# A change to a kernel

A Trainium2 kernel in raw Bass. Each change is traced through the code before it is run; then its result is given, and at the end why.

## The inputs

From the reference program:

~~~python
D_MODEL = 1024
BATCH = 1
SEQ = 256
DEPTH = 1
DEC_BATCH = 8
DEC_SEQ = 16
PAST_LEN = 128
CHUNK = 64
HEAD_DIM = 64
H_A = 8
H_B = 8
D_A = H_A * 2 * HEAD_DIM
D_B = H_B * HEAD_DIM
BAND_CHUNKS = 8
REL_CLIP = 128
Q_BLOCK = 128
SPLITS = [D_A, 2 * D_A, 3 * D_A, 3 * D_A + D_B, 3 * D_A + 2 * D_B, 3 * D_A + 3 * D_B,
          3 * D_A + 3 * D_B + D_MODEL]
N_IN = 3 * D_A + 3 * D_B + 2 * D_MODEL
N_EXPERTS = 64
TOP_K = 8
N_GROUP = 8
TOPK_GROUP = 4
D_EXPERT = 256
ROUTED_SCALE = 2.5
EXPERT_BLOCK = 256
ALPHA = (2 * DEPTH) ** 0.25
BETA = (8 * DEPTH) ** -0.25
LN_EPS = 1e-5
NEG = -1e30
kernel_name = "streaming_diffattn_chunkband_moe_step"
~~~

The reference program's inputs, by name, type and shape:

~~~text
x_prompt: float32 [1, 256, 1024]
x_sample: float32 [8, 16, 1024]
cache_k_diff: float32 [1, 8, 128, 8, 2, 64]
cache_v_diff: float32 [1, 8, 128, 8, 128]
cache_k_band: float32 [1, 8, 128, 8, 64]
cache_v_band: float32 [1, 8, 128, 8, 64]
c_prompt: float32 [1, 1024]
c_sample: float32 [8, 1024]
w_ada: float32 [1, 1024, 6144]
b_ada: float32 [1, 6144]
w_in: float32 [1, 1024, 6656]
b_in: float32 [1, 6656]
lambda_q1: float32 [1, 64]
lambda_k1: float32 [1, 64]
lambda_q2: float32 [1, 64]
lambda_k2: float32 [1, 64]
subln_g: float32 [1, 128]
rel_bias: float32 [1, 8, 257]
p_a: float32 [1, 1024, 1024]
p_b: float32 [1, 512, 1024]
w_out: float32 [1, 1024, 1024]
ln1_g: float32 [1, 1024]
ln1_b: float32 [1, 1024]
w_router: float32 [1, 1024, 64]
e_bias: float32 [1, 64]
w1: float32 [1, 64, 1024, 256]
w3: float32 [1, 64, 1024, 256]
w2: float32 [1, 64, 256, 1024]
ws1: float32 [1, 1024, 256]
ws3: float32 [1, 1024, 256]
ws2: float32 [1, 256, 1024]
ln2_g: float32 [1, 1024]
ln2_b: float32 [1, 1024]
~~~

## The kernel

This version passes the check below. Parts that the changes do not touch are left out, as marked.

~~~python
from contextlib import ExitStack
import concourse.bass as bass
import concourse.mybir as mybir
import numpy as np
ALU = mybir.AluOpType
ACT = mybir.ActivationFunctionType
AX = mybir.AxisListType
F32 = mybir.dt.float32
F16 = mybir.dt.float16
I32 = mybir.dt.int32
U32 = mybir.dt.uint32
F32R = mybir.dt.float32r
P = 128
D = 1024
# ... lines 15 to 18 left out
TOK = NT * P
# ... lines 20 to 26 left out
CW = 512
E, TOPK, NG, TOPG, F = 64, 8, 8, 4, 256
SLOTS = 64
BASE = 32
PAIRS = E // 2
XB = E + (TOK * TOPK - E * (BASE + 1)) // SLOTS
NBLK = PAIRS + XB
# ... lines 34 to 38 left out
PW = 2
# ... lines 40 to 44 left out
def layer_norm(dve, link, ln, out, x):
# ... lines 46 to 51 left out
    dve.wait_ge(ln.rstd_done, ln.count)
# ... lines 53 to 56 left out
    ln.power, ln.count = t.power, 0
# ... lines 58 to 63 left out
def make_link(eng, sem):
    count = [0]
    def link(ins):
        count[0] += 1
        ins.then_inc(sem, 1)
        eng.wait_ge(sem, count[0])
# ... lines 70 to 73 left out
def conditioning(nc, t, constants):
    PS = t.PS
    with ExitStack() as ctx:
        sb = lambda n, s, d=F32: ctx.enter_context(nc.sbuf_tensor(n, s, d))
        sem = t.phase_semaphore
# ... lines 79 to 93 left out
        silu_done, ct_mm, ct_zero, ct_done = sem("silu_done"), sem("ct_mm"), sem("ct_zero"), sem("ct_done")
# ... lines 95 to 99 left out
        def _(sp):
            sp.dma_start(c_rows[0:1, :], t.c_prompt).then_inc(c_in, 16)
            sp.dma_start(c_rows[1:NC, :], t.c_sample).then_inc(c_in, 16)
            for j in range(4):
                src = t.b_ada.rearrange("l (c j n) -> l j c n", j=4, n=P)[:, j, 0:NA]
                sp.dma_start(b_q[32 * j:32 * j + 32], src.to_broadcast([32, NA, P])).then_inc(bada_in, 16)
# ... lines 106 to 123 left out
        def _(act):
            act.wait_ge(c_in, 32)
            act.activation(c_rows[:, :], c_rows[:, :], ACT.Silu).then_inc(silu_done, 1)
            constants.scalar(act)
            for n in range(6):
                act.wait_ge(ut_mm, n + 1)
                tile, half = n // 2, n % 2
# ... lines 131 to 133 left out
        def _(dve):
# ... lines 135 to 152 left out
            for n in range(6):
                dve.wait_ge(ut_hi, n + 1)
                tile, half = n // 2, n % 2
# ... lines 156 to 164 left out
        def _(pe):
            pe.wait_ge(t.ident_done, 2)
            pe.wait_ge(silu_done, 1)
# ... lines 168 to 179 left out
            for n in range(6):
                tile, half = n // 2, n % 2
# ... lines 182 to 187 left out
def projection_in(nc, t, constants):
    PS = t.PS
    with ExitStack() as ctx:
        sb = lambda n, s, d=F32: ctx.enter_context(nc.sbuf_tensor(n, s, d))
        sem = t.phase_semaphore
# ... lines 193 to 230 left out
        def _(sp):
# ... lines 232 to 234 left out
            for c in range(NCH):
                if c not in QC:
# ... lines 237 to 239 left out
                    sp.dma_start(b_row[:, b % 2], t.b_in[:, CW * c:CW * c + CW].to_broadcast([P, CW])).then_inc(brow_in[b % 2], 16)
                if c < NA:
# ... lines 242 to 246 left out
                    for j in range(4):
                        sp.dma_start(b_q[32 * j:32 * j + 32, c % 2], t.b_ada[:, CW * (A0 + c) + P * j:CW * (A0 + c) + P * j + P].to_broadcast([32, P])).then_inc(ada_in, 16)
# ... lines 249 to 329 left out
        def _(act):
            k_done = [0]
            def hi_part(i):
                if i < 2 * NCH:
# ... lines 334 to 336 left out
                    act.copy(w_hi[:, i % 2].rearrange("p k n -> p (k n)"), t.raw[:, i % 2].rearrange("p k n -> p (k n)")).then_inc(hi_done, 1)
# ... lines 338 to 346 left out
            for c in range(NCH):
                hi_part(2 * c + 1)
                hi_part(2 * c + 2)
                for n in of_chunk[c]:
                    i = jobs[n][1]
                    if c in QC:
                        act.wait_ge(z_mm, n + 1)
                        u = QC[c] + i
                        act.activation(t.qT[:, u], PS[:, n % 5, 0:TOK], ACT.Identity, bias=b_col[:, u:u + 1]).then_inc(z_ev_act, 1)
# ... lines 356 to 366 left out
        def _(dve):
# ... lines 368 to 378 left out
            for c in range(NCH):
# ... lines 380 to 389 left out
                for n in of_chunk[c]:
                    i = jobs[n][1]
                    dve.wait_ge(z_mm, n + 1)
                    if c in GC:
# ... lines 394 to 398 left out
                        dve.sem_inc(z_ev_dve, 1)
# ... lines 400 to 404 left out
def attention_constants(t, sb, sb_early):
    sem = t.phase_semaphore
# ... lines 407 to 424 left out
    PS = t.PS
# ... lines 426 to 428 left out
    def sync_early(sp):
        sp.dma_start(table[:, :], t.rel_bias[0]).then_inc(table_in, 16)
        for i, v in enumerate((t.lq1, t.lk1, t.lq2, t.lk2)):
            sp.dma_start(lamv[:, i], v.to_broadcast([P, HD])).then_inc(lam_in, 16)
        sp.dma_start(t.sub_g[:, :], t.subln_g.to_broadcast([P, 2 * HD])).then_inc(g_in, 16)
# ... lines 434 to 461 left out
        link = make_link(dve, dve_step)
# ... lines 463 to 515 left out
def attention_prompt(nc, t):
    PS = t.PS
    GR = [(tile, g) for tile in range(2) for g in range(6)]
    with ExitStack() as ctx:
        sb = lambda n, s, d=F32: ctx.enter_context(nc.sbuf_tensor(n, s, d))
        sem = t.phase_semaphore
# ... lines 522 to 549 left out
        def _(pe):
            def scores(n):
# ... lines 552 to 555 left out
                for hh in range(2):
                    for j in range(2):
                        rows, u = heads(g, j, hh)
# ... lines 559 to 612 left out
        def _(dve):
# ... lines 614 to 653 left out
            def normalise(tile):
# ... lines 655 to 658 left out
                dve.tensor_tensor(o3, o3, t.sub_g[:, :].unsqueeze(1).to_broadcast([P, HA, P]), ALU.mult).then_inc(o_norm, 1)
# ... lines 660 to 671 left out
        def _(act):
            def out_turned(tile):
                for n, b in enumerate((0, 1, 2) if tile == 0 else (2, 0, 1)):
                    act.wait_ge(ot_mm, 3 * tile + n + 1)
                    dst = t.oaT[:, 4 * b:4 * b + 4] if b < 2 else t.obT[:, :]
                    act.copy(dst[:, :, P * tile:P * tile + P], PS[:, 5 + n * tile].rearrange("p (k q) -> p k q", k=4)).then_inc(ot_ev, 1)
            for n in range(len(GR) + 2):
# ... lines 679 to 696 left out
                if n >= 2:
# ... lines 698 to 700 left out
                    act.copy(dst, PS[:, 4, 0:256]).then_inc(o_done, 1)
# ... lines 702 to 704 left out
def attention_sample(nc, t):
    PS = t.PS
    SW = PAST + NF
    with ExitStack() as ctx:
        sb = lambda n, s, d=F32: ctx.enter_context(nc.sbuf_tensor(n, s, d))
        sem = t.phase_semaphore
# ... lines 711 to 749 left out
        def _(pe):
# ... lines 751 to 759 left out
            def scores(b):
# ... lines 761 to 764 left out
                for g in range(3):
                    for i in range(4):
                        u = 4 * g + i
                        rows = slice(32 * i, 32 * i + 32)
# ... lines 769 to 821 left out
        def _(act):
            def keys(b):
                for g in range(3):
# ... lines 825 to 828 left out
                    act.copy(kcT[:, 4 * g:4 * g + 4].rearrange("p u s -> p (u s)"), PS[:, n % 2]).then_inc(kct_ev, 1)
# ... lines 830 to 838 left out
            for b in range(NSEQ):
# ... lines 840 to 842 left out
                act.copy(PT[:, :, :].rearrange("p m s -> p (m s)"), PS[:, 3:5].rearrange("p b x -> p (b x)")[:, 0:6 * P]).then_inc(pt_ev, 1)
# ... lines 844 to 847 left out
            for n in range(2):
# ... lines 849 to 851 left out
                for b in range(4):
                    for j in range(2):
                        rows = slice(64 * j, 64 * j + 64)
                        ins = act.copy(ob[rows, b], src[rows, b, :, j])
                ins.then_inc(sot_ev, 1)
            for n in range(2):
                act.wait_ge(join_mm, n + 1)
                act.copy(On[:, 4 * n:4 * n + 4].rearrange("p b e -> p (b e)"), PS[:, 2 + n]).then_inc(join_ev, 1)
# ... lines 860 to 864 left out
        def _(dve):
# ... lines 866 to 868 left out
            def queries(b):
                if b >= 2:
                    dve.wait_ge(ssc_mm, b - 1)
                for j in range(2):
                    rows = slice(64 * j, 64 * j + 64)
                    ins = dve.tensor_copy(qbd[rows, b % 2, :, NF * j:NF * j + NF], t.qT[rows, :, 256 + NF * b:256 + NF * b + NF])
# ... lines 875 to 888 left out
            for b in range(NSEQ):
# ... lines 890 to 897 left out
                dve.tensor_tensor(Os[:, :, b], PS[:, 5, 0:3 * P].rearrange("p (g e) -> p g e", g=3),
                                  sums[:, b % 2].unsqueeze(2).to_broadcast([P, 3, P]), ALU.mult).then_inc(os_done, 1)
# ... lines 900 to 904 left out
            link(dve.tensor_tensor(On[:, :, :], On[:, :, :], sss[:, :].unsqueeze(2).to_broadcast([P, NSEQ, P]), ALU.mult))
            dve.tensor_tensor(On[:, :, :], On[:, :, :], t.sub_g[:, :].unsqueeze(1).to_broadcast([P, NSEQ, P]),
                              ALU.mult).then_inc(on_done, 1)
def projection_out(nc, t):
    PS = t.PS
    with ExitStack() as ctx:
        sb = lambda n, s, d=F32: ctx.enter_context(nc.sbuf_tensor(n, s, d))
        sem = t.phase_semaphore
        M = sb("M", [P, NT, D])
        MT = sb("MT", [P, KD, TOK])
        U2 = sb("U2", [P, NT, D])
        Wa = sb("Wa", [P, 2, KD, CW])
        Wb = sb("Wb", [P, 2, DB // P, CW])
        G = sb("gates_sb", [P, NT, 2, CW])
        gated = sb("gated", [P, 2, CW])
        gate1, shift2, scale2 = sb("gate1", [P, 2, D]), sb("shift2", [P, 2, D]), sb("scale2", [P, 2, D])
        ln1 = sb("ln1", [P, 2, D])
# ... lines 922 to 930 left out
        block = ctx.enter_context(nc.Block())
        jobs = [(c, n) for c in range(2) for n in range(NT)]
        @block.sync
        def _(sp):
# ... lines 935 to 938 left out
            for c in range(2):
                cols = slice(CW * c, CW * c + CW)
# ... lines 941 to 950 left out
            sp.dma_start(ln1[:, 0], t.ln1_g.to_broadcast([P, D])).then_inc(vec_in, 16)
            sp.dma_start(ln1[:, 1], t.ln1_b.to_broadcast([P, D])).then_inc(vec_in, 16)
# ... lines 953 to 962 left out
            for n in range(NT):
                sp.wait_ge(u2_done, n + 1)
                sp.dma_start(t.h_dram[P * n:P * n + P], U2[:, n]).then_inc(u2_out, 16)
            sp.wait_ge(u2_out, 16 * NT)
        @block.tensor
        def _(pe):
# ... lines 969 to 982 left out
            def turn(n):
                pe.wait_ge(m_ev, NT + 1 + n)
                for half in range(2):
                    j = 2 * n + half
                    if j >= 2:
                        pe.wait_ge(mt_ev, j - 1)
                    for k in range(4):
                        mm = pe.transpose(PS[:, 4 + j % 2, P * k:P * k + P], M[:, n, P * (4 * half + k):P * (4 * half + k) + P], t.ident[:, :])
# ... lines 991 to 1003 left out
            def turn_u2(n):
                pe.wait_ge(u2_done, n + 1)
                for half in range(2):
                    j = 2 * n + half
                    if j >= 2:
                        pe.wait_ge(u2t_ev, j - 1)
                    for k in range(4):
                        mm = pe.transpose(PS[:, 4 + j % 2, P * k:P * k + P], U2[:, n, P * (4 * half + k):P * (4 * half + k) + P], t.ident[:, :])
# ... lines 1012 to 1026 left out
        def _(act):
            for mm, ev, dst in ((mt_mm, mt_ev, MT), (u2t_mm, u2t_ev, t.hT)):
                for j in range(6):
                    act.wait_ge(mm, j + 1)
                    act.copy(dst[:, 4 * (j % 2):4 * (j % 2) + 4, P * (j // 2):P * (j // 2) + P],
                             PS[:, 4 + j % 2].rearrange("p (k q) -> p k q", k=4)).then_inc(ev, 1)
        @block.vector
        def _(dve):
            link = make_link(dve, dve_step)
            for m, (c, n) in enumerate(jobs):
# ... lines 1037 to 1039 left out
                link(dve.tensor_tensor(M[:, n, CW * c:CW * c + CW], gated[:, 0], gated[:, 1], ALU.add))
                dve.sem_inc(m_ev, 1)
            dve.wait_ge(vec_in, 16 * (NT + 8))
            for n in range(NT):
# ... lines 1044 to 1048 left out
                dve.sem_inc(y_ev, 1)
# ... lines 1050 to 1064 left out
def routing(nc, t):
    PS = t.PS
    with ExitStack() as ctx:
        sb = lambda n, s, d=F32: ctx.enter_context(nc.sbuf_tensor(n, s, d))
        sem = t.phase_semaphore
        wr, wr_in = t.wr, t.wr_in
        ws13 = sb("ws13", [P, KD, 2, F])
        ws2 = sb("ws2_sb", [P, 2, D])
# ... lines 1073 to 1077 left out
        cmp, tie, gi = sb("cmp", [P, NG, NG]), sb("tie", [P, NG, NG]), sb("gi", [P, NG, NG], I32)
        t8, i8, i8f = sb("t8", [P, 8]), sb("i8", [P, 8], U32), sb("i8f", [P, 8])
        oh = sb("oh", [P, NT, TOPK, E])
        tmp = sb("tmp", [P, TOPK, E])
# ... lines 1082 to 1084 left out
        io_i, io = sb("io_i", [P, P], I32), sb("io", [P, P])
        tk_i, tk = sb("tk_i", [P, NT], I32), sb("tk", [P, NT])
        cnt, ext, inc, base = sb("cnt", [P, E]), sb("ext", [P, E]), sb("inc", [P, E]), sb("base", [P, E])
        one_e = sb("one_e", [P, E])
        code, code2 = sb("code", [P, E]), sb("code2", [P, E])
# ... lines 1090 to 1100 stand in the diff
        r_mm, sig_done, mask_done, rank_mm, cnt_mm, code_done, list_mm, iota_done = (sem(x) for x in
            ("r_mm", "sig_done", "mask_done", "rank_mm", "cnt_mm", "code_done", "list_mm", "riota_done"))
        s_mm, s_silu, s_hid, st_mm, st_ev, sy_mm, sy_ev, rc_done = (sem(x) for x in
            ("s_mm", "s_silu", "s_hid", "st_mm", "st_ev", "sy_mm", "sy_ev", "rc_done"))
        dve_step = sem("route_dve")
        block = ctx.enter_context(nc.Block())
        @block.sync
        def _(sp):
            sp.dma_start(ebias[:, :], t.e_bias.to_broadcast([P, E])).then_inc(eb_in, 16)
# ... lines 1110 to 1116 left out
            sp.dma_start(t.vec[:, 2], t.ln2_g.to_broadcast([P, D])).then_inc(t.vec_in, 16)
            sp.dma_start(t.vec[:, 3], t.ln2_b.to_broadcast([P, D])).then_inc(t.vec_in, 16)
        @block.gpsimd
        def _(pool):
# ... lines 1121 to 1123 left out
            pool.iota(at_i[:, :, :], pattern=[[TOPK * P, NT], [1, TOPK]], base=1, channel_multiplier=TOPK).then_inc(iota_done, 1)
        @block.tensor
        def _(pe):
# ... lines 1127 to 1151 left out
            for n in range(NT):
# ... lines 1153 to 1160 left out
                    pe.wait_ge(sy_ev, n)
                for c in range(2):
                    for j in range(2):
                        mm = pe.matmul(PS[:, 4 + 3 * c], sh_T[:, n % 2, j], ws2[:, j, CW * c:CW * c + CW], start=j == 0, stop=j == 1)
# ... lines 1165 to 1171 stand in the diff
        def _(act):
            for n in range(NT):
                act.wait_ge(r_mm, n + 1)
                act.activation(sc[:, n], PS[:, n, 0:E], ACT.Sigmoid).then_inc(sig_done, 1)
# ... lines 1176 to 1180 left out
            for n in range(NT):
# ... lines 1182 to 1184 left out
                act.copy(sh_T[:, n % 2].rearrange("p j q -> p (j q)"), PS[:, 6, 0:2 * P]).then_inc(st_ev, 1)
                act.wait_ge(sy_mm, n + 1)
                for c in range(2):
                    ins = act.copy(t.acc[:, n, CW * c:CW * c + CW], PS[:, 4 + 3 * c])
                ins.then_inc(sy_ev, 1)
        @block.vector
        def _(dve):
            link = make_link(dve, dve_step)
            dve.wait_ge(iota_done, 4)
            link(dve.tensor_copy(io[:, :], io_i[:, :]))
# ... lines 1195 to 1203 stand in the diff
            link(dve.memset(one_e[:, :], 1.0))
            dve.wait_ge(eb_in, 16)
            def hidden(n):
                dve.wait_ge(s_silu, n + 1)
                dve.tensor_tensor(sh_h[:, n].rearrange("r (j p) -> r p j", j=2), sh_g[:, n % 2].rearrange("r (p j) -> r p j", j=2),
                                  PS[:, SB[n], F:2 * F].rearrange("r (p j) -> r p j", j=2), ALU.mult).then_inc(s_hid, 1)
            for n in range(NT):
# ... lines 1211 to 1216 left out
                mine = gs[:, :].unsqueeze(2).to_broadcast([P, NG, NG])
                other = gs[:, :].unsqueeze(1).to_broadcast([P, NG, NG])
                link(dve.tensor_tensor(cmp[:, :, :], other, mine, ALU.is_equal))
# ... lines 1220 to 1224 left out
                link(dve.tensor_scalar(gm[:, :], gm[:, :], float(TOPG), None, ALU.is_lt))
                link(dve.tensor_scalar(gn[:, :], gm[:, :], -1.0, 1e30, ALU.add, ALU.mult))
                b3 = bi[:, :].rearrange("p (g e) -> p g e", g=NG)
                link(dve.tensor_tensor(b3, b3, gm[:, :].unsqueeze(2).to_broadcast([P, NG, 8]), ALU.mult))
                link(dve.tensor_tensor(b3, b3, gn[:, :].unsqueeze(2).to_broadcast([P, NG, 8]), ALU.add))
# ... lines 1230 to 1232 left out
                link(dve.tensor_tensor(oh[:, n], io[:, 0:E].unsqueeze(1).to_broadcast([P, TOPK, E]),
                                       i8f[:, :].unsqueeze(2).to_broadcast([P, TOPK, E]), ALU.is_equal))
                with nc.allow_low_precision("a count of at most one"):
                    dve.tensor_reduce(mask[:, n], oh[:, n].rearrange("p k e -> p e k"), AX.X, ALU.add).then_inc(mask_done, 1)
                link(dve.tensor_tensor(tmp[:, :, :], oh[:, n], sc[:, n].unsqueeze(1).to_broadcast([P, TOPK, E]), ALU.mult))
# ... lines 1238 to 1245 left out
            link(dve.tensor_scalar(ext[:, :], cnt[:, :], float(BASE), None, ALU.is_gt))
            for m in range(1, (TOK - BASE + SLOTS - 1) // SLOTS):
                link(dve.scalar_tensor_tensor(ext[:, :], cnt[:, :], float(BASE + SLOTS * m), ext[:, :], ALU.is_gt, ALU.add))
# ... lines 1249 to 1252 left out
            link(dve.tensor_scalar(base[:, :], base[:, :], float(SLOTS), float(PAIRS * SLOTS - BASE), ALU.mult, ALU.add))
            link(dve.tensor_tensor(base[:, :], base[:, :], io_b[:, :], ALU.subtract))
            for n in range(NT):
                dve.wait_ge(rank_mm, n + 1)
                link(dve.tensor_tensor(code2[:, :], PS[:, n, 64:64 + E], io_b[:, :], ALU.add))
                link(dve.scalar_tensor_tensor(code[:, :], PS[:, n, 64:64 + E], float(BASE), base[:, :], ALU.is_ge, ALU.mult))
                link(dve.tensor_tensor(code[:, :], code[:, :], code2[:, :], ALU.add))
                link(dve.tensor_tensor(tmp[:, :, :], oh[:, n], code[:, :].unsqueeze(1).to_broadcast([P, TOPK, E]), ALU.mult))
                link(dve.tensor_reduce(ck[:, :], tmp[:, :, :], AX.X, ALU.add))
                link(dve.tensor_copy(rows[:, :], ck[:, :]))
                link(dve.tensor_scalar(si[:, :], rows[:, :], SLOTS - 1, None, ALU.bitwise_and))
                link(dve.tensor_scalar(ci[:, :], rows[:, :], 6, None, ALU.logical_shift_right))
                link(dve.tensor_copy(sf[:, :], si[:, :]))
# ... lines 1266 to 1284 stand in the diff
    with ExitStack() as ctx:
        sb = lambda n, s, d=F32: ctx.enter_context(nc.sbuf_tensor(n, s, d))
        sem = t.phase_semaphore
        XG = t.hT[:, :, :].rearrange("p k q -> p (k q)")[0:SLOTS, 0:2 * D].rearrange("p (i d) -> p i d", i=2)
        XGo = t.hT[:, :, :].rearrange("p k q -> p (k q)")[0:SLOTS, 2 * D:3 * D]
# ... lines 1290 to 1304 stand in the diff
            return [eng.value_load(t.ov[0:1, bass.ds(n * 2 + c, 1)], min_val=0, max_val=XB) for c in range(3)]
        def extra(eng, lo, hi, step):
            with eng.If(lo < hi):
                with eng.Fori(lo, hi) as g:
                    step(g)
        def once_above(eng, semaphore, count):
            if not isinstance(count, int) or count > 0:
                eng.wait_ge(semaphore, count)
        def stand_alone(eng):
            eng.sem_inc(waited, 1)
        LOOPS = (PAIRS - 3) // PW
        def loops(eng, body):
            for n in range(PW):
                body(n, n, 0, n)
            with eng.Fori(1, LOOPS) as it:
                for i in range(PW):
                    body(it * PW + i, i, it, None)
            for n in range(LOOPS * PW, PAIRS):
                body(n, n % PW, n // PW, n)
# ... lines 1324 to 1326 left out
        def _(sp):
            def body(n, i, it, fixed):
                if within(fixed, PW):
                    sp.wait_ge(h_mm, n + 1)
                    for c in range(2):
                        used = sp.value_load(t.ov[0:1, bass.ds(n * 2 + (c + 1), 1)], min_val=0, max_val=XB)
                        sp.wait_ge(o_h, used + 1)
                        stand_alone(sp)
                        load_up(sp, t, n * 2 + (c + WB), 2 * i + c)
                    sp.wait_ge(yy_mm, n + 1)
                    stand_alone(sp)
                    for c in range(2):
                        load_down(sp, t, n * 2 + (c + WB), 2 * i + c)
# ... lines 1340 to 1387 stand in the diff
            total = pool.value_load(t.ov[0:1, E:E + 1], min_val=0, max_val=XB)
            pool.wait_ge(o_out, total * 16 + 16)
            pool.wait_ge(o_in, total * 16 + 32)
            stand_alone(pool)
        @block.tensor
        def _(pe):
            def turn(n, i, it):
                pe.wait_ge(g_in[i], (it + 1) * 16)
                once_above(pe, xt_ev, n)
                stand_alone(pe)
                for k in range(KD):
                    mm = pe.transpose(PS[:, XT_B, SLOTS * k:SLOTS * k + SLOTS], XG[:, i, P * k:P * k + P], t.ident[0:SLOTS, 0:SLOTS])
                mm.then_inc(xt_mm, 1)
            def up(n, i, it):
                for c in range(2):
                    pe.wait_ge(t.wup_in[2 * i + c], (it + 1) * 32)
                pe.wait_ge(xt_ev, n + 1)
# ... lines 1405 to 1410 left out
                mm.then_inc(h_mm, 1)
            def turn_extra():
                for k in range(KD):
                    mm = pe.transpose(PS[:, 3, SLOTS * k:SLOTS * k + SLOTS], XGo[:, P * k:P * k + P], t.ident[0:SLOTS, 0:SLOTS])
                mm.then_inc(o_xt, 1)
            def extra_block(slot, it):
                def step(g):
                    pe.wait_ge(o_xe, g + 1)
# ... lines 1419 to 1422 left out
                    mm.then_inc(o_h, 1)
                    pe.wait_ge(o_in, (g + 2) * 16)
                    stand_alone(pe)
                    turn_extra()
                    pe.wait_ge(o_hid, g + 1)
                    stand_alone(pe)
                    for j in range(2):
                        mm = pe.transpose(PS[:, HT_B, SLOTS * j:SLOTS * j + SLOTS], hido[:, P * j:P * j + P], t.ident[0:SLOTS, 0:SLOTS])
# ... lines 1431 to 1437 stand in the diff
                            mm = pe.matmul(PS[64 * h:64 * h + 64, XY_B], hidTo[:, j], t.W2[:, slot, j, CW * h:CW * h + CW], start=j == 0, stop=j == 1)
                    mm.then_inc(o_y, 1)
                return step
            def body(n, i, it, fixed):
                first = extra_bounds(pe, n)
                up(n, i, it)
                if within(fixed, 1):
                    turn(n + 1, (i + 1) % PW, it + (i + 1) // PW)
                for c in range(2):
                    extra(pe, first[c], first[c + 1], extra_block(2 * i + c, it))
                pe.wait_ge(hid_done, n + 1)
                once_above(pe, ht_ev, n)
                stand_alone(pe)
                for j in range(2):
                    mm = pe.transpose(PS[:, HT_B, SLOTS * j:SLOTS * j + SLOTS], hid[:, i, P * j:P * j + P], t.ident[0:SLOTS, 0:SLOTS])
                mm.then_inc(ht_mm, 1)
# ... lines 1454 to 1460 stand in the diff
                        for c in range(2):
                            mm = pe.matmul(PS[64 * h + 32 * c:64 * h + 32 * c + 32, Y_B], hidT[:, i, j, 32 * c:32 * c + 32],
                                           t.W2[:, 2 * i + c, j, CW * h:CW * h + CW], start=j == 0, stop=j == 1)
                mm.then_inc(yy_mm, 1)
            pe.sem_inc(o_h, 1)
            turn(0, 0, 0)
            pe.wait_ge(o_in, 16)
# ... lines 1468 to 1470 left out
        def _(act):
            def evict(n, i):
                act.wait_ge(xt_mm, n + 1)
                once_above(act, h_mm, n - PW + 1)
                act.copy(XT[:, i].rearrange("p k s -> p (k s)"), PS[:, XT_B]).then_inc(xt_ev, 1)
            def silu(n, i):
                act.wait_ge(h_mm, n + 1)
                once_above(act, hid_done, n - PW + 1)
                act.activation(sg[:, i], PS[0:SLOTS, UP_B + i, 0:F], ACT.Silu).then_inc(silu_done, 1)
            def turned_extra(count):
                act.wait_ge(o_xt, count)
                act.copy(XTo[:, :, :].rearrange("p k s -> p (k s)"), PS[:, 3]).then_inc(o_xe, 1)
            def step(g):
# ... lines 1484 to 1489 stand in the diff
                if within(fixed, 1):
# ... lines 1491 to 1496 stand in the diff
        @block.vector
        def _(dve):
            def hidden(n, i):
                dve.wait_ge(silu_done, n + 1)
                once_above(dve, ht_mm, n - PW + 1)
                dve.tensor_tensor(hid[:, i].rearrange("r (j p) -> r p j", j=2), sg[:, i].rearrange("r (p j) -> r p j", j=2),
                                  PS[SLOTS:P, UP_B + i, 0:F].rearrange("r (p j) -> r p j", j=2), ALU.mult).then_inc(hid_done, 1)
            def step(g):
                dve.wait_ge(o_silu, g + 1)
                dve.tensor_tensor(hido[:, :].rearrange("r (j p) -> r p j", j=2), sgo[:, :].rearrange("r (p j) -> r p j", j=2),
                                  PS[SLOTS:P, XH_B, 0:F].rearrange("r (p j) -> r p j", j=2), ALU.mult).then_inc(o_hid, 1)
                dve.wait_ge(o_ht, g + 1)
# ... lines 1509 to 1515 stand in the diff
                for c in range(2):
                    extra(dve, first[c], first[c + 1], step)
                dve.wait_ge(ht_mm, n + 1)
                once_above(dve, yy_mm, n - PW + 1)
# ... lines 1520 to 1527 stand in the diff
    OWN = 3
    REST = TOPK - OWN
    with ExitStack() as ctx:
        sb = lambda n, s, d=F32: ctx.enter_context(nc.sbuf_tensor(n, s, d))
        sem = t.phase_semaphore
        G = sb("G", [P, NT, TOPK, D])
# ... lines 1534 to 1536 left out
        row_in = [[sem(f"row_in{n}_{k}") for k in range(TOPK)] for n in range(NT)]
# ... lines 1538 to 1540 left out
        block = ctx.enter_context(nc.Block())
        @block.gpsimd
        def _(pool):
# ... lines 1544 to 1547 left out
                pool.wait_ge(scaled, n + 1)
                pool.tensor_tensor(a, a, vec[:, 3], ALU.add).then_inc(y_done, 1)
            for n in range(NT):
                rsqrts(pool, ln, n)
                if n < NT - 1:
# ... lines 1553 to 1559 stand in the diff
            for n in range(NT):
                sp.wait_ge(y_done, n + 1)
                dst = t.yp[P * n:P * n + P] if n < 2 else t.ys
                sp.dma_start(dst, t.acc[:, n]).then_inc(fin_out, 16)
            sp.wait_ge(fin_out, 16 * NT)
        @block.tensor
        def _(pe):
            pe.wait_ge(diag_done, 1)
            for n in range(NT):
                if n >= 2:
                    pe.wait_ge(sum_ev, n - 1)
                for i in range(REST):
                    pe.wait_ge(row_in[n][OWN + i], 16)
                    for c in range(2):
                        mm = pe.matmul(PS[:, 2 * (n % 2) + c], diag[:, n, i], G[:, n, OWN + i, CW * c:CW * c + CW],
# ... lines 1575 to 1577 left out
        def _(dve):
# ... lines 1579 to 1583 left out
            for n in range(NT):
# ... lines 1585 to 1590 left out
                dve.sem_inc(sum_ev, 1)
# ... lines 1592 to 1596 left out
                if n < NT - 1:
                    dve.sem_inc(normed, 1)
# ... lines 1599 to 1606 left out
OUTS = [("y_prompt", (1, SEQ, D)), ("y_sample", (NSEQ, NF, D)),
# ... lines 1608 to 1613 left out
def streaming_layer(nc, a, o):
# ... lines 1615 to 1636 left out
    t.kbs = o["k_band_sample"].rearrange("l b s h d -> (l b s) (h d)")
    t.vbp = o["v_band_prompt"].rearrange("l b s h d -> (l b s) (h d)")
    t.vbs = o["v_band_sample"].rearrange("l b s h d -> (l b s) (h d)")
    t.mod = nc.dram_tensor("mod", (1 + NSEQ, 6 * D), F32, kind="Internal").ap()
# ... lines 1641 to 1647 stand in the diff
        def scoped(scope, name, shape, dtype=F32):
            used.append(name)
            return scope.enter_context(nc.sbuf_tensor(f"{name}_{len(used)}", shape, dtype))
        t.power = scoped(ctx, "power", [P, 2 * NSEQ])
        t.ident = scoped(ctx, "ident", [P, P])
        t.X = scoped(ctx, "X", [P, NT, D])
        t.wr = scoped(ctx, "wr", [P, KD, E])
        t.hT = scoped(ctx, "hT", [P, KD, TOK])
        t.ident_done = ctx.enter_context(nc.semaphore("ident_done"))
        t.wup_in = [ctx.enter_context(nc.semaphore(f"wup_in{i}")) for i in range(WB)]
        t.wdown_in = [ctx.enter_context(nc.semaphore(f"wdown_in{i}")) for i in range(WB)]
# ... lines 1659 to 1674 left out
        def load_mod_of(sp, dst, g, part, s):
            if g == 0:
                src = t.mod[0:1, D * part:D * part + D].to_broadcast([P, D])
            else:
                src = bass.AP(t.mod.tensor, 6 * D + D * part, [[6 * D, NSEQ], [0, NF], [1, D]])
# ... lines 1680 to 1685 left out
        with ExitStack() as mixer:
            t.oaT = scoped(mixer, "oaT", [P, HA, TOK])
            t.obT = scoped(mixer, "obT", [P, 4, TOK])
            with ExitStack() as attention:
                t.qT = scoped(attention, "qT", [P, NU, TOK])
                t.kT = scoped(attention, "kT", [P, NU, TOK])
                t.V = scoped(attention, "V", [P, NT, DA + DB])
                t.alibi_p = scoped(attention, "alibi_p", [P, HA, 256])
                t.band_p = scoped(attention, "band_p", [P, HB, 256])
                t.sbias = scoped(attention, "sbias", [P, 3, PAST + NF])
                t.sub_g = scoped(attention, "sub_g", [P, 2 * HD])
                t.neg_lam = scoped(attention, "neg_lam", [P, 1])
                t.join = scoped(attention, "join", [P, 64])
                with ExitStack() as scope:
                    t.raw = scoped(scope, "raw", [P, 2, 4, CW])
                    t.u_hi = scoped(scope, "u_hi", [P, KD, TOK], F32R)
                    t.u_lo = scoped(scope, "u_lo", [P, NT, KD, P], F32R)
                    t.cT = scoped(scope, "cT", [P, KD, 32])
                    t.win_in = [phase_semaphore(f"win_in{i}") for i in range(2)]
                    with ExitStack() as early:
                        constants = attention_constants(t, lambda name, shape, dtype=F32: scoped(scope, name, shape, dtype),
                                                        lambda name, shape, dtype=F32: scoped(early, name, shape, dtype))
                        conditioning(nc, t, constants)
                    projection_in(nc, t, constants)
                t.kc = scoped(attention, "kc", [P, 2, NU, P])
                t.kcache_in = [phase_semaphore(f"kcache_in{i}") for i in range(2)]
                attention_prompt(nc, t)
                attention_sample(nc, t)
            recycle()
            t.wr_in = phase_semaphore("wr_in")
            projection_out(nc, t)
# ... lines 1717 to 1723 stand in the diff
        with ExitStack() as scope:
            t.W13 = scoped(scope, "W13", [P, WB, 2, KD, F])
            t.W2 = scoped(scope, "W2", [P, WB, 2, D])
            routing(nc, t)
            experts(nc, t)
        combine(nc, t)
def kernel(**inputs):
# ... lines 1731 to 1734 left out
    for name in INS:
        x = np.ascontiguousarray(inputs[name])
        arrays[name] = x
        a[name] = nc.dram_tensor(name, x.shape, mybir.dt.from_np(x.dtype), kind="ExternalInput").ap()
    for name, shape in OUTS:
        o[name] = nc.dram_tensor(name, shape, F32, kind="ExternalOutput").ap()
# ... lines 1741 to 1743 left out
~~~

## The check

Each version is built for the chip and then run in the instruction-level simulator with its race detector on. The run must end, and the outputs must be finite and agree with the reference within bounds. A version can fail by a data race, a semaphore race, a deadlock, NaN or inf, wrong values, a read of memory that it has not written, or a refusal by the build. The simulator fills memory that was never written with NaN and refuses most reads of bytes that still belong to an earlier tile.

## Change 1, to the kernel above

~~~diff
--- before.py
+++ after.py
@@ -1090,11 +1090,10 @@
         ck, rows = sb("ck", [P, TOPK]), sb("rows", [P, TOPK], I32)
         si, ci = sb("si", [P, TOPK], I32), sb("ci", [P, TOPK], I32)
         sf, cf = sb("sf", [P, TOPK]), sb("cf", [P, TOPK])
-        SL, io_m = sb("SL", [P, TOPK, P]), sb("io_m", [P, P])
+        SL = sb("SL", [P, TOPK, SLOTS])
         CB = sb("CB", [P, TOPK, NBLK])
         io_b, at_i, at = sb("io_b", [P, E]), sb("at_i", [P, NT, TOPK], I32), sb("at", [P, NT, TOPK])
-        half = sb("half", [P, 1])
-        none, place, dest = sb("none", [P, NBLK]), sb("place", [P, NBLK]), sb("dest_r", [P, NBLK], I32)
+        none, place = sb("none", [SLOTS, NBLK]), sb("place", [SLOTS, NBLK])
         sh_g, sh_h, sh_T = sb("sh_g", [P, 2, F]), sb("sh_h", [P, NT, F]), sb("sh_T", [P, 2, 2, P])
         SB = (4, 5, 7)
         ws_in, eb_in = sem("ws_in"), sem("eb_in")
@@ -1165,7 +1164,7 @@
                 mm.then_inc(sy_mm, 1)
                 pe.wait_ge(code_done, n + 1)
                 for k in range(TOPK):
-                    mm = pe.matmul(PS[:, 5, 0:NBLK], SL[:, k], CB[:, k],
+                    mm = pe.matmul(PS[0:SLOTS, 5, 0:NBLK], SL[:, k], CB[:, k],
                                    start=n + k == 0, stop=n == NT - 1 and k == TOPK - 1)
                 mm.then_inc(list_mm, 1)
         @block.scalar
@@ -1195,9 +1194,6 @@
             link(dve.tensor_copy(tk[:, :], tk_i[:, :]))
             link(dve.tensor_copy(at[:, :, :], at_i[:, :, :]))
             link(dve.tensor_scalar(io_b[:, :], io[:, 0:E], float(BASE), None, ALU.mult))
-            link(dve.tensor_scalar(half[:, :], tk[:, 0:1], float(SLOTS), None, ALU.is_ge))
-            for h in range(2):
-                link(dve.tensor_copy(io_m[:, SLOTS * h:SLOTS * h + SLOTS], io[:, 0:SLOTS]))
             link(dve.tensor_scalar(tie[:, :, :], gi[:, :, :], 0.0, None, ALU.is_gt))
             link(dve.tensor_scalar(tri[:, :], io[:, :], tk[:, 0:1], None, ALU.is_gt))
             link(dve.memset(ones[:, :], 1.0))
@@ -1266,19 +1262,18 @@
                 link(dve.tensor_copy(cf[:, :], ci[:, :]))
                 if n:
                     dve.wait_ge(list_mm, n)
-                dve.tensor_tensor(SL[:, :, :], io_m[:, :].unsqueeze(1).to_broadcast([P, TOPK, P]),
-                                  sf[:, :].unsqueeze(2).to_broadcast([P, TOPK, P]), ALU.is_equal)
+                dve.tensor_tensor(SL[:, :, :], io[:, 0:SLOTS].unsqueeze(1).to_broadcast([P, TOPK, SLOTS]),
+                                  sf[:, :].unsqueeze(2).to_broadcast([P, TOPK, SLOTS]), ALU.is_equal)
                 link(dve.tensor_tensor(CB[:, :, :], io[:, 0:NBLK].unsqueeze(1).to_broadcast([P, TOPK, NBLK]),
                                        cf[:, :].unsqueeze(2).to_broadcast([P, TOPK, NBLK]), ALU.is_equal))
                 dve.tensor_tensor(CB[:, :, :], CB[:, :, :], at[:, n].unsqueeze(2).to_broadcast([P, TOPK, NBLK]), ALU.mult).then_inc(code_done, 1)
             dve.wait_ge(list_mm, NT)
-            lists = PS[:, 5, 0:NBLK]
+            lists = PS[0:SLOTS, 5, 0:NBLK]
             link(dve.tensor_scalar(none[:, :], lists, 0.5, float(2 ** 16), ALU.is_lt, ALU.mult))
             link(dve.scalar_tensor_tensor(place[:, :], lists, -1.0, none[:, :], ALU.add, ALU.add))
-            link(dve.tensor_copy(dest[:, :], place[:, :]))
-            link(dve.tensor_scalar(t.tokens[:, 0:NBLK], dest[0:SLOTS, :], 3, None, ALU.logical_shift_right))
-            link(dve.memset(t.tokens[:, NBLK:NBLK + 2], 2 ** 16))
-            dve.tensor_scalar(t.dest[:, :], place[:, :], 2.0, half[:, 0:1], ALU.mult, ALU.add)
+            link(dve.tensor_copy(t.dest[:, :], place[:, :]))
+            link(dve.tensor_scalar(t.tokens[:, 0:NBLK], t.dest[:, :], 3, None, ALU.logical_shift_right))
+            dve.memset(t.tokens[:, NBLK:NBLK + 2], 2 ** 16)
 def experts(nc, t):
     PS = t.PS
     XT_B, UP_B, HT_B, Y_B, XH_B, XY_B = 0, 1, 4, 5, 6, 7
@@ -1290,15 +1285,15 @@
         XT, XTo = sb("XT", [P, PW, KD, SLOTS]), sb("XTo", [P, KD, SLOTS])
         sg, hid, hidT = sb("sg", [SLOTS, PW, F]), sb("hid", [SLOTS, PW, F]), sb("hidT", [P, PW, 2, SLOTS])
         sgo, hido, hidTo = sb("sgo", [SLOTS, F]), sb("hido", [SLOTS, F]), sb("hidTo", [P, 2, SLOTS])
-        Y, Yo = sb("Y", [P, PW, CW]), sb("Yo", [P, CW])
+        Y, Yo = sb("Y", [SLOTS, PW, D]), sb("Yo", [SLOTS, D])
         ix, ixo = sb("ix", [SLOTS, PW], I32), sb("ixo", [SLOTS, 1], I32)
-        dx, dxo = sb("dx", [P, PW], I32), sb("dxo", [P, 1], I32)
+        dx, dxo = sb("dx", [SLOTS, PW], I32), sb("dxo", [SLOTS, 1], I32)
         g_in = [sem(f"g_in{i}") for i in range(PW)]
         y_out = [sem(f"y_out{i}") for i in range(PW)]
-        ix_done, dx_done, xt_mm, xt_ev, h_mm, silu_done, hid_done, ht_mm, ht_ev, yy_mm, yy_ev = (sem(x) for x in
-            ("ix_done", "dx_done", "xt_mm", "xt_ev", "h_mm", "esilu_done", "hid_done", "ht_mm", "ht_ev", "yy_mm", "yy_ev"))
-        o_ix, o_dx, o_in, o_xt, o_xe, o_h, o_silu, o_hid, o_ht, o_he, o_y, o_ye, o_out = (sem(x) for x in
-            ("o_ix", "o_dx", "o_in", "o_xt", "o_xe", "o_h", "o_silu", "o_hid", "o_ht", "o_he", "o_y", "o_ye", "o_out"))
+        ix_done, dx_done, xt_mm, xt_ev, h_mm, silu_done, hid_done, ht_mm, ht_ev, yy_mm, yy_left, yy_right = (sem(x) for x in
+            ("ix_done", "dx_done", "xt_mm", "xt_ev", "h_mm", "esilu_done", "hid_done", "ht_mm", "ht_ev", "yy_mm", "yy_left", "yy_right"))
+        o_ix, o_dx, o_in, o_xt, o_xe, o_h, o_silu, o_hid, o_ht, o_he, o_y, o_left, o_right, o_out = (sem(x) for x in
+            ("o_ix", "o_dx", "o_in", "o_xt", "o_xe", "o_h", "o_silu", "o_hid", "o_ht", "o_he", "o_y", "o_left", "o_right", "o_out"))
         waited = sem("waited")
         block = ctx.enter_context(nc.Block())
         def extra_bounds(eng, n):
@@ -1340,48 +1335,48 @@
             loops(sp, body)
         @block.gpsimd
         def _(pool):
-            def gather(n, i, count):
+            def gather(n, i, count, turned):
                 pool.tensor_copy(ix[:, i:i + 1], t.tokens[:, bass.ds(n, 1)]).then_inc(ix_done, 1)
+                once_above(pool, xt_mm, turned)
                 pool.wait_ge(ix_done, count)
                 stand_alone(pool)
                 pool.indirect_dma_start(XG[:, i], None, t.h_dram, bass.IndirectOffsetOnAxis(ap=ix[:, i:i + 1], axis=0),
                                         bounds_check=TOK - 1, oob_is_err=False).then_inc(g_in[i], 16)
-            def gather_extra(g, count):
+            def gather_extra(g, count, turned):
                 pool.tensor_copy(ixo[:, 0:1], t.tokens[:, bass.ds(g + PAIRS, 1)]).then_inc(o_ix, 1)
+                once_above(pool, o_xt, turned)
                 pool.wait_ge(o_ix, count)
                 stand_alone(pool)
                 pool.indirect_dma_start(XGo, None, t.h_dram, bass.IndirectOffsetOnAxis(ap=ixo[:, 0:1], axis=0),
                                         bounds_check=TOK - 1, oob_is_err=False).then_inc(o_in, 16)
             def step(g):
-                pool.wait_ge(o_xt, g + 2)
-                gather_extra(g + 2, g + 3)
-                pool.wait_ge(o_ye, g + 2)
+                gather_extra(g + 2, g + 3, g + 2)
                 pool.tensor_copy(dxo[:, 0:1], t.dest[:, bass.ds(g + PAIRS, 1)]).then_inc(o_dx, 1)
                 pool.wait_ge(o_dx, g + 1)
+                pool.wait_ge(o_left, g + 2)
+                pool.wait_ge(o_right, g + 2)
                 stand_alone(pool)
                 pool.indirect_dma_start(t.y_dram, bass.IndirectOffsetOnAxis(ap=dxo[:, 0:1], axis=0), Yo[:, :], None,
-                                        bounds_check=TOK * TOPK * 2 - 1, oob_is_err=False).then_inc(o_out, 16)
+                                        bounds_check=TOK * TOPK - 1, oob_is_err=False).then_inc(o_out, 16)
             def body(n, i, it, fixed):
                 first = extra_bounds(pool, n)
                 if within(fixed, 3):
-                    pool.wait_ge(xt_mm, n + 2)
-                    gather(n + 3, (i + 1) % 2, n + 4)
+                    gather(n + 3, (i + 1) % 2, n + 4, n + 2)
                 for c in range(2):
                     extra(pool, first[c], first[c + 1], step)
-                pool.wait_ge(yy_ev, n + 1)
                 pool.tensor_copy(dx[:, i:i + 1], t.dest[:, bass.ds(n, 1)]).then_inc(dx_done, 1)
                 pool.wait_ge(dx_done, n + 1)
+                pool.wait_ge(yy_left, n + 1)
+                pool.wait_ge(yy_right, n + 1)
                 stand_alone(pool)
                 pool.indirect_dma_start(t.y_dram, bass.IndirectOffsetOnAxis(ap=dx[:, i:i + 1], axis=0), Y[:, i], None,
-                                        bounds_check=TOK * TOPK * 2 - 1, oob_is_err=False).then_inc(y_out[i], 16)
-            gather(0, 0, 1)
-            gather(1, 1, 2)
-            gather_extra(0, 1)
-            pool.dma_start(Yo[:, 0:128], t.h_dram[0:P, 0:128]).then_inc(o_out, 16)
-            pool.wait_ge(xt_mm, 1)
-            gather(2, 0, 3)
-            pool.wait_ge(o_xt, 1)
-            gather_extra(1, 2)
+                                        bounds_check=TOK * TOPK - 1, oob_is_err=False).then_inc(y_out[i], 16)
+            gather(0, 0, 1, 0)
+            gather(1, 1, 2, 0)
+            gather_extra(0, 1, 0)
+            pool.dma_start(Yo[:, 0:128], t.h_dram[0:SLOTS, 0:128]).then_inc(o_out, 16)
+            gather(2, 0, 3, 1)
+            gather_extra(1, 2, 1)
             loops(pool, body)
             for i in range(PW):
                 pool.wait_ge(y_out[i], 16 * PAIRS // PW)
@@ -1431,7 +1426,8 @@
                     mm.then_inc(o_ht, 1)
                     pe.wait_ge(t.wdown_in[slot], (it + 1) * 16)
                     pe.wait_ge(o_he, g + 1)
-                    pe.wait_ge(o_ye, g + 1)
+                    pe.wait_ge(o_left, g + 1)
+                    pe.wait_ge(o_right, g + 1)
                     stand_alone(pe)
                     for j in range(2):
                         for h in range(2):
@@ -1454,7 +1450,8 @@
                 for c in range(2):
                     pe.wait_ge(t.wdown_in[2 * i + c], (it + 1) * 16)
                 pe.wait_ge(ht_ev, n + 1)
-                once_above(pe, yy_ev, n)
+                once_above(pe, yy_left, n)
+                once_above(pe, yy_right, n)
                 stand_alone(pe)
                 for j in range(2):
                     for h in range(2):
@@ -1484,6 +1481,9 @@
                 act.wait_ge(o_h, g + 2)
                 act.activation(sgo[:, :], PS[0:SLOTS, XH_B, 0:F], ACT.Silu).then_inc(o_silu, 1)
                 turned_extra(g + 2)
+                act.wait_ge(o_out, g * 16 + 16)
+                act.wait_ge(o_y, g + 1)
+                act.copy(Yo[:, CW:D], PS[SLOTS:P, XY_B]).then_inc(o_right, 1)
             def body(n, i, it, fixed):
                 first = extra_bounds(act, n)
                 silu(n, i)
@@ -1491,6 +1491,10 @@
                     evict(n + 1, (i + 1) % PW)
                 for c in range(2):
                     extra(act, first[c], first[c + 1], step)
+                act.wait_ge(yy_mm, n + 1)
+                once_above(act, y_out[i], it * 16)
+                act.copy(Y[:, i, CW:D], PS[SLOTS:P, Y_B]).then_inc(yy_right, 1)
+            act.sem_inc(o_right, 1)
             evict(0, 0)
             turned_extra(1)
             loops(act, body)
@@ -1509,7 +1513,7 @@
                 dve.tensor_copy(hidTo[:, :, :].rearrange("p j s -> p (j s)"), PS[:, HT_B, 0:P]).then_inc(o_he, 1)
                 dve.wait_ge(o_out, g * 16 + 16)
                 dve.wait_ge(o_y, g + 1)
-                dve.tensor_copy(Yo[:, :], PS[:, XY_B]).then_inc(o_ye, 1)
+                dve.tensor_copy(Yo[:, 0:CW], PS[0:SLOTS, XY_B]).then_inc(o_left, 1)
             def body(n, i, it, fixed):
                 first = extra_bounds(dve, n)
                 hidden(n, i)
@@ -1520,8 +1524,8 @@
                 dve.tensor_copy(hidT[:, i].rearrange("p j s -> p (j s)"), PS[:, HT_B, 0:P]).then_inc(ht_ev, 1)
                 dve.wait_ge(yy_mm, n + 1)
                 once_above(dve, y_out[i], it * 16)
-                dve.tensor_copy(Y[:, i], PS[:, Y_B]).then_inc(yy_ev, 1)
-            dve.sem_inc(o_ye, 1)
+                dve.tensor_copy(Y[:, i, 0:CW], PS[0:SLOTS, Y_B]).then_inc(yy_left, 1)
+            dve.sem_inc(o_left, 1)
             loops(dve, body)
 def combine(nc, t):
     PS = t.PS
@@ -1553,7 +1557,7 @@
                     scale(n)
         @block.sync
         def _(sp):
-            rows = t.y_dram.rearrange("(t k h) d -> t k (h d)", k=TOPK, h=2)
+            rows = t.y_dram.rearrange("(t k) d -> t k d", k=TOPK)
             for n in range(NT):
                 for k in (3, 0, 4, 1, 5, 2, 6, 7):
                     sp.dma_start(G[:, n, k], rows[P * n:P * n + P, k]).then_inc(row_in[n][k], 16)
@@ -1641,7 +1645,7 @@
     t.rev_dram = nc.dram_tensor("rev_table", (HB, 3 * CLIP), F32, kind="Internal").ap()
     t.gates = nc.dram_tensor("gates", (len(GC), TOK, CW), F32, kind="Internal").ap()
     t.h_dram = nc.dram_tensor("h_rows", (TOK, D), F32, kind="Internal").ap()
-    t.y_dram = nc.dram_tensor("expert_rows", (TOK * TOPK * 2, CW), F32, kind="Internal").ap()
+    t.y_dram = nc.dram_tensor("expert_rows", (TOK * TOPK, D), F32, kind="Internal").ap()
     with ExitStack() as ctx:
         t.PS = ctx.enter_context(nc.psum_tensor("PS", [P, 8, CW], F32))
         used = []
@@ -1717,7 +1721,7 @@
         t.acc = scoped(ctx, "acc", [P, NT, D])
         t.wts = scoped(ctx, "wts", [P, NT, TOPK])
         t.tokens = scoped(ctx, "tokens", [SLOTS, NBLK + 2], I32)
-        t.dest = scoped(ctx, "dest", [P, NBLK], I32)
+        t.dest = scoped(ctx, "dest", [SLOTS, NBLK], I32)
         t.ov = scoped(ctx, "ov", [1, E + 1], I32)
         t.vec = scoped(ctx, "vec", [P, 4, D])
         t.vec_in = phase_semaphore("vec7_in")
~~~

### Trace

1. Hunks in order.
- Routing buffers: `SL` becomes [P, 8, 64]; `none` and `place` become [64, NBLK]; `io_m`, `half` and `dest` go.
- List matmul: the output is `PS[0:SLOTS, 5, 0:NBLK]`.
- The DVE set-up of `half` and `io_m` is removed.
- Routing tail: `SL` is built from `io[:, 0:SLOTS]`, `t.dest` from a linked copy; the last memset is unlinked.
- `Y` [64, 2, 1024], `Yo` [64, 1024], `dx` and `dxo` on 64 partitions; `yy_ev` splits into `yy_left`/`yy_right`, `o_ye` into `o_left`/`o_right`.
- Pool: the `xt_mm`/`o_xt` waits move behind the index copy; the eviction waits move behind the `dx`/`dxo` copy; the bounds are halved.
- PE waits on both halves, in the extra step and in the body.
- ACT gains copies from partitions 64-127 of banks 7 and 5, and a seed for `o_right`.
- DVE copies only partitions 0-63.
- `combine` view, `y_dram` as (3072, 1024), `t.dest` [64, NBLK].

2. Constants. 256 + 8·16 = 384 tokens, so NT = 3. XB = 64 + (3072 − 2112)//64 = 79, NBLK = 111, PAIRS = 32, LOOPS = 14. Space: `Y` goes from 4 to 8 KiB per partition and `Yo` from 2 to 4 KiB, while routing shrinks. The total is not formed here.

3. Routing values. `at` = 1024n + 8p + k + 1, so `place` = 8·token + k for a filled slot and 65535 for an empty one. Formerly the row was 2·place + half in a (6144, 512) tensor. Now it is `place` in (3072, 1024): largest row 3071 = `TOK * TOPK - 1`, and 65535 is skipped through `oob_is_err=False`. `combine` reads `(t k) d`, row 8t + k, which agrees. The matmul has lhsT [128, 64] and rhs [128, 111], output on partitions 0-63; `start=n + k == 0` still opens the group once. `t.dest` is I32 and its copy is linked before the shift reads it. The removed links carried only self-waits on `dve_step`. The unlinked memset writes columns 111-112, disjoint from the shift's 0-110, and takes the place of the former unlinked last instruction, with the block end behind it.

4. Half layout. PE writes `PS[64*h + 32*c : ... + 32, Y_B]` from `W2[..., CW*h : CW*h+CW]`. Partitions 0-63 hold columns 0-511 of slots 0-63, partitions 64-127 hold columns 512-1023. DVE fills `Y[:, i, 0:CW]` and ACT `Y[:, i, CW:D]`: each row is whole before the scatter. The ACT copy reads PSUM from partition 64 and writes SBUF from partition 0, 64 partitions of fp32, one input. NCC_IBIR297 concerns SBUF inputs of DVE instructions, and this copy has none. About a partition shift on ScalarE the Trainium skill does not say; this stays a small build risk.

5. Do ACT and DVE collide in bank 5 or 7? Both wait `yy_mm >= n + 1` and read together. The Trainium skill, "PSUM — Partial Sum Buffer", warns that two engines on one bank × quadrant collide even as readers, while different quadrants of one bank ran clean. DVE takes quadrants 0-1, ACT quadrants 2-3. PE's next write waits for `yy_left` and `yy_right` at n. On the chip this closes; a detector working by whole bank is a residual risk.

6. Body counts. n = 0: PE skips both waits, ACT skips `y_out`, Pool needs `yy_left`, `yy_right` ≥ 1. n = 15 (i = 1, it = 7): ACT waits `y_out[1] >= 112`, seven earlier scatters of that slot, as DVE does. n = 31: PE needs both ≥ 31, Pool ≥ 32. ACT's new wait `yy_mm >= n + 1` needs `hid_done` n+1 (from `silu(n)`, earlier on ACT), `ht_ev` n+1 (DVE) and `yy_right` n (ACT's previous body). ACT's `y_out` wait needs scatter n−2, which needs only `yy_right` n−1. `evict(n + 1)` comes before the new wait. No cycle forms.

7. Extra steps. The seeds set `o_left` and `o_right` to 1. Step g = 0: PE passes on the seeds and raises `o_y` to 1; ACT waits `o_out >= 16` (the prologue DMA into `Yo[:, 0:128]`), copies, `o_right` = 2; Pool needs 2. Step g: ACT's `o_out >= 16g + 16` needs scatter g−1. ACT order is silu, `turned_extra(g + 2)`, copy; `o_xt` g+2 is raised by PE before `o_y` g+1, so the waits resolve in sequence. The prologue DMA has matching [64, 128] shapes.

8. Moved index write, the gather. In `gather(2, 0, 3, 1)` the instruction `pool.tensor_copy(ix[:, 0:1], ...)` now precedes `once_above(pool, xt_mm, 1)`. The last reader of `ix[:, 0:1]` is the indirect DMA of `gather(0, 0, 1, 0)`, whose completion raises `g_in[0]`. Formerly `pool.wait_ge(xt_mm, 1)` stood before the copy, and PE's `turn(0)` waits `g_in[0] >= 16` before raising `xt_mm`: the copy was ordered after that DMA's completion. What orders it now? Pool's waits between the two are `ix_done >= 2` and `o_ix >= 1`, both raised by Pool's own copies. Neither follows from `g_in[0]`. Queue order remains, and the Trainium skill, "GPSIMD Engine Reference", states that a Q7 core starts the next Pool instruction as soon as its own share is done, with no barrier between cores. The descriptors are generated by a pair of cores, and the copy writes partitions 0-63, served by cores 0-3. No semaphore ties the DMA's read of the index to the overwrite: an unordered write-after-read on `ix[:, 0]`.

9. The same pattern elsewhere. `gather_extra(1, 2, 1)` overwrites `ixo` before `o_xt >= 1`, with the DMA of `gather_extra(0, 1, 0)` possibly in flight; the only wait between them implying a DMA completion is `xt_mm >= 1`, which covers `g_in[0]`, not `o_in`. In body 0 the copy into `ix[:, 1]` is covered by neither `xt_mm >= 2` nor `g_in[1]`, unless `o_xt >= 1` implies it through PE lines left out.

10. Scatter indices. Body n = 2 writes `dx[:, 0]`, last read by scatter 0. Formerly `yy_ev >= 3` came first, and DVE raised it after `y_out[0] >= 16`. Now the copy precedes those waits. Pool has seen `yy_left >= 2` (slot 1, it = 0, no `y_out` wait) and `xt_mm >= 4`. PE raises the latter in body 2, before its `yy_left >= 2` wait and after only `yy_left >= 1`. Scatter 0's completion is not implied. `dxo` in step 1 likewise loses the chain through `o_out >= 32`.

11. Weighing. Layout, bounds, counts and seeds close in steps 3 to 7, with small risks at the shifted ACT copy and the shared banks. Steps 8 to 10 find index buffers overwritten with no semaphore path from the indirect DMA that last read them. The first is `ix[:, 0:1]` in the Pool prologue of `experts`; it is independent of data and schedule. The forecast is a data race there, provided the detector holds the index read open until the DMA completes.

Verdict before the run: it fails with a data race (chance of passing: 22 in 100).

### Result

The version failed with a data race.

~~~text
RaceCondition: Single-core race (core 0)
WRITE(ix) without proper synchronization with prior op READ(ix) that updates g_in0 to 16, but this WRITE only waited on g_in0 >= 0 since its last clear or decrement (8 increments before that are not counted).
Prior Instruction I-5373 :  PL DMACopy out=[dt.float32@hT_5_set:[[3072, 64], [1, 1024]]] in=[dt.float32@h_rows_set:[[1024, 384], [1, 1024]], dt.int32@ix_set:[[2, 64], [1, 1]], R[Pool_val_383_5371]] queue=qPoolDynamic mode=Copy oob_is_err=False cce_op=AluOpType.bypass single_packet=False ant_dge_precooked=False  update:S[g_in0]+=16
Current Instruction I-5387 :  PL TensorCopy out=[dt.int32@ix_set:[[2, 64], [1, 1]]] in=[dt.int32@tokens_41_set+2:[[113, 64], [1, 1]]]  update:S[ix_done]++1
~~~

## Trying a fix

Step 8 found it. I-5387 is the `ix[:, 0:1]` copy of `gather(2, 0, 3, 1)`; I-5373 is the gather reading it, raising `g_in0` to 16, whereas the copy waited for 0. Steps 9 and 10 name the siblings `ixo`, `dx` and `dxo`; all need their waits first.

~~~diff
--- before.py
+++ after.py
@@ -1337,6 +1337,6 @@
         def _(pool):
             def gather(n, i, count, turned):
+                once_above(pool, xt_mm, turned)
                 pool.tensor_copy(ix[:, i:i + 1], t.tokens[:, bass.ds(n, 1)]).then_inc(ix_done, 1)
-                once_above(pool, xt_mm, turned)
                 pool.wait_ge(ix_done, count)
                 stand_alone(pool)
@@ -1344,6 +1344,6 @@
                                         bounds_check=TOK - 1, oob_is_err=False).then_inc(g_in[i], 16)
             def gather_extra(g, count, turned):
+                once_above(pool, o_xt, turned)
                 pool.tensor_copy(ixo[:, 0:1], t.tokens[:, bass.ds(g + PAIRS, 1)]).then_inc(o_ix, 1)
-                once_above(pool, o_xt, turned)
                 pool.wait_ge(o_ix, count)
                 stand_alone(pool)
@@ -1352,8 +1352,8 @@
             def step(g):
                 gather_extra(g + 2, g + 3, g + 2)
+                pool.wait_ge(o_left, g + 2)
+                pool.wait_ge(o_right, g + 2)
                 pool.tensor_copy(dxo[:, 0:1], t.dest[:, bass.ds(g + PAIRS, 1)]).then_inc(o_dx, 1)
                 pool.wait_ge(o_dx, g + 1)
-                pool.wait_ge(o_left, g + 2)
-                pool.wait_ge(o_right, g + 2)
                 stand_alone(pool)
                 pool.indirect_dma_start(t.y_dram, bass.IndirectOffsetOnAxis(ap=dxo[:, 0:1], axis=0), Yo[:, :], None,
@@ -1365,8 +1365,8 @@
                 for c in range(2):
                     extra(pool, first[c], first[c + 1], step)
+                pool.wait_ge(yy_left, n + 1)
+                pool.wait_ge(yy_right, n + 1)
                 pool.tensor_copy(dx[:, i:i + 1], t.dest[:, bass.ds(n, 1)]).then_inc(dx_done, 1)
                 pool.wait_ge(dx_done, n + 1)
-                pool.wait_ge(yy_left, n + 1)
-                pool.wait_ge(yy_right, n + 1)
                 stand_alone(pool)
                 pool.indirect_dma_start(t.y_dram, bass.IndirectOffsetOnAxis(ap=dx[:, i:i + 1], axis=0), Y[:, i], None,
~~~

`xt_mm` and `o_xt` now carry the gathers' completions to the index copies. `yy_left` and `yy_right` carry `y_out`, and `o_left` and `o_right` carry `o_out`, before `dx` and `dxo` are overwritten. No count changes, and each moved wait depends only on earlier Pool work, so no cycle appears. The residual risk is a second fault behind the first: the ACT and DVE reads of one bank, or the loops that the failed run did not reach. Chance of passing: 87 in 100.

The patched version passed the check.

The patched version passed the check and was not run on a chip. It cures the fault: each index copy again follows the chain to the completion of the DMA that last read its column. It gives up only the overlap of these copies with the waits; the half layout stays. The forecast's "depends only on earlier Pool work" is false: `yy_left` also needs PE's `yy_mm`, which waits for `wdown_in`. No hunk was run alone.

## Why change 1 failed

The rule comes from the message: the indirect DMA's read of its index column counts as open until the DMA's semaphore is raised, and whoever overwrites the column has to be ordered after that increment. In the original kernel the `xt_mm` wait before the copy did this, because PE's `turn` waits for `g_in[i]` first. Whether the overwrite would do harm on a chip is unsettled, as it turns on when the DMA reads its index.

The trace in hindsight. Step 8 decided it and named the reported pair. Step 6's "needs only `yy_right` n−1" is false: scatter n−2 also waits for `yy_left` n−1, and it stands behind Pool's earlier waits.

Step 8's argument from Q7 cores does not establish harm on a chip: `ix_done >= 2` marks the completion of a later Pool copy, so the outcome depends on when the index is read.

The message settles step 11's proviso about the detector. The patched version keeps the shifted ACT copy and the banks shared by quadrant, so the doubts of steps 4 and 5 close for build and simulator only. Step 9's remark on `ix[:, 1]` rested on left-out PE lines, and step 10's `xt_mm >= 4` on the unprinted `within`.

To carry over. When a wait is moved from before an index copy to after it, check whether that wait was the only chain to the completion semaphore of the indirect DMA that last read that index column. Do this for every reused index buffer, gather and scatter alike.
